# A change to a kernel

A Trainium2 kernel in raw Bass. Each change is traced through the code before it is run; then its result is given, and at the end why.

## The inputs

From the reference program:

~~~python
D_MODEL = 1024
BATCH = 1
SEQ = 256
DEPTH = 2
GRID_W = 64
CTX_LEN = 256
N_MIXERS = 2
N_RET_LAYERS = (DEPTH + 1) // 2
N_DIFF_LAYERS = DEPTH // 2
RET_HEADS = 4
RET_DK = D_MODEL // RET_HEADS
RET_DV = 2 * RET_DK
RET_CHUNK = 128
RET_IN = 2 * RET_HEADS * RET_DK + 3 * RET_HEADS * RET_DV
DIFF_HEADS = 8
DIFF_D = D_MODEL // (2 * DIFF_HEADS)
DIFF_Q_BLOCK = 128
FFN_HIDDEN = ((8 * D_MODEL // 3 + 127) // 128) * 128
CONV_W = 3
ROPE_BASE = 10000.0
EPS = 1e-6
DEPTH_2 = 1
HEAD_DIM = 64
N_HEADS_A = 8
N_HEADS_B = 8
D_A = N_HEADS_A * HEAD_DIM
D_B = N_HEADS_B * HEAD_DIM
N_IDX_HEADS = 8
IDX_DIM = 64
D_RNN = 512
N_RNN_BLOCKS = 8
RNN_BLOCK = D_RNN // N_RNN_BLOCKS
CONV_WIDTH = 4
LRU_C = 8.0
D_FF = 4 * D_MODEL
MOBA_BLOCK = 256
MOBA_TOPK = 3
DSA_MAX_TOPK = 256
Q_BLOCK = 128
N_BUCKETS = 32
MAX_DISTANCE = 128
N_BRANCHES = 3
N_ATTN_HEADS = N_HEADS_A + N_HEADS_B
NEG = -1e30
D_IN = sum(IN_SPLITS)
IN_OFFSETS = tuple(int(o) for o in np.cumsum(IN_SPLITS)[:-1])
def setup_inputs(seed=0):
    out = dict(first_inputs(seed))
    for name, value in second_inputs(seed + 1).items():
        if name != "x":
            out[name + "_2"] = value
    return out
def setup_inputs(seed=0):
    import zlib
    import numpy as np
    out = dict(_drawn_inputs(seed))
    spreads = {}
    factors = {'diff_lq1': 2.963,
     'diff_lk1': 4.29,
     'diff_lq2': 2.922,
     'diff_lk2': 3.953,
     'ffn_conv_b': 5.168,
     'b_r_2': 8.0,
     'b_i_2': 4.522}
    for name, (base, spread) in spreads.items():
        noise = np.random.default_rng([zlib.crc32(name.encode()), seed]).standard_normal(out[name].shape)
        drawn = base * np.exp(spread * noise) if base else spread * noise
        out[name] = __import__('jax').numpy.asarray(drawn.astype(out[name].dtype))
    for name, factor in factors.items():
        out[name] = (out[name] * factor).astype(out[name].dtype)
    return out
~~~

## The kernel

This version passes the check below. Parts that the changes do not touch are left out, as marked.

~~~python
import math
from contextlib import ExitStack
import numpy as np
import concourse.bass as bass
from concourse import mybir
ALU = mybir.AluOpType
ACT = mybir.ActivationFunctionType
AX = mybir.AxisListType
F32 = mybir.dt.float32
F32R = mybir.dt.float32r
BF16 = mybir.dt.bfloat16
P = 128
D = 1024
KD = D // P
SEQ, CTX = 256, 256
TOK = SEQ + CTX
# ... lines 17 to 29 left out
SLOTS = 4
# ... lines 31 to 40 left out
    half = width // 2
# ... lines 42 to 104 left out
MIXG0, MLPG0, CW0, CB0, BR0, BI0, LAM0, SUB0 = 64, 72, 80, 96, 100, 104, 108, 112
# ... lines 106 to 111 left out
    def mark(self, ins, sem):
        ins.then_inc(sem, 1)
        self.n[sem.name] = self.n.get(sem.name, 0) + 1
        self.last = sem
    def settle(self):
        if self.last is not None:
            self.eng.wait_ge(self.last, self.value(self.last))
# ... lines 119 to 128 left out
        self.base, self.i, self.per, self.start = 0, None, 0, 0
    def now(self):
        return self.base if self.i is None else self.base + self.i * self.per
    def next(self):
        v = self.now()
        self.base += 1
        return v
# ... lines 136 to 143 left out
def build(nc, a, out):
    ctx = ExitStack()
    with ctx:
# ... lines 147 to 155 left out
        uh = sb("uh", [P, KD, TOK], F32R)
        ul = sb("ul", [P, KD, TOK], F32R)
# ... lines 158 to 161 left out
        res = sb("res", [P, 4, D])
# ... lines 163 to 172 left out
        acol = sb("acol", [P, 2, 8])
        st = sb("st", [P, 80])
# ... lines 175 to 184 left out
        ps = ctx.enter_context(nc.psum_tensor("ps", [P, 8, 512], F32))
# ... lines 186 to 212 left out
        xn = area(8, 4, D)
        ptmp = area(0, 4, 512)
        gb = area(44, 2, D)
        gn = area(52, D)
# ... lines 217 to 276 left out
        normed = ptmp.rearrange("p b (c n) -> p (b c) n", c=2)
# ... lines 278 to 303 left out
        hi_done = sem("hi_done")
        lo_done = sem("lo_done")
        ak_hi, ak_lo = sem("ak_hi"), sem("ak_lo")
        unit_used = sem("unit_used")
        turned = sem("turned")
        act_evac = sem("act_evac")
        emptied = sem("emptied")
        act_own = sem("act_own")
        vec_own = sem("vec_own")
# ... lines 313 to 333 left out
        rows_done, tile_done = sem("rows_done"), sem("tile_done")
        h_ready = sem("h_ready")
        rms_done = sem("rms_done")
        rstd_ready = sem("rstd_ready")
        xn_vec = sem("xn_vec")
        acol_ready = sem("acol_ready")
        u_half = sem("u_half")
        half_done, y_squared = sem("half_done"), sem("y_squared")
        u_high = sem("u_high")
        u_low = sem("u_low")
# ... lines 344 to 378 left out
        gain_loaded, out_ready = sem("gain_loaded"), sem("out_ready")
# ... lines 380 to 384 left out
        S_MIX = S_UP1 + 11 + 6
        S_MUP = S_MIX + 16 + 3 + 2
        @block.sync
        def _(sp):
            S = Count()
            def load(parts):
                s = S.next()
                for j in range(SLOTS):
                    sp.wait_ge(lo_done, s * SLOTS + (j - SLOTS + 1))
# ... lines 394 to 398 left out
            def cols(w, c0, n=512):
# ... lines 400 to 414 left out
            sp.dma_start(res[:, 0:2, :], a["x"][0].rearrange("(t p) n -> p t n", p=P)).then_inc(rows_in[0], 16)
            sp.dma_start(res[:, 2:4, :], a["ctx"][0].rearrange("(t p) n -> p t n", p=P)).then_inc(rows_in[1], 16)
# ... lines 417 to 500 left out
        def _(pe):
# ... lines 502 to 512 left out
            def units(fresh=False):
                s = S.next()
                for j in range(SLOTS):
                    pe.wait_ge(lo_done, s * SLOTS + (j + 1))
                    if fresh:
                        pe.wait_ge(u_low, SLOTS * (turned_norms[0] - 1) + (j + 1))
                    yield j
            def step_tokens(tiles, n=512, skip=lambda t: 0, fresh=False):
                hb = open_group()
                for j in units(fresh):
# ... lines 523 to 529 left out
                    mm.then_inc(unit_used, 1)
            def step_features(n, fresh=False):
                hb = open_group()
                for j in units(fresh):
# ... lines 534 to 539 left out
                    mm.then_inc(unit_used, 1)
# ... lines 541 to 553 left out
            def step_down(bank0, tiles, first, last, late=True, kt=None, half=False, src=None, finish=False, apart=False):
# ... lines 555 to 558 left out
                for p, some in enumerate(passes):
# ... lines 560 to 562 left out
                    for j in range(SLOTS):
                        if p == 0:
                            pe.wait_ge(lo_done, s * SLOTS + (j + 1))
                            if late:
                                pe.wait_ge(ak_lo, x * SLOTS + (j + 1))
                        for t in some:
                            if kt is None:
# ... lines 570 to 576 left out
                        if p == len(passes) - 1:
                            mm.then_inc(unit_used, 1)
                        elif j == SLOTS - 1:
                            mm.then_inc(rows_done, 1)
            def finish_apart(bank0, tiles):
                for c in range(2):
                    for j in range(SLOTS):
# ... lines 584 to 586 left out
                        if c:
                            mm.then_inc(unit_used, 1)
                        elif j == SLOTS - 1:
                            mm.then_inc(half_done, 1)
            def turn_rows(batch, n, loads):
                pe.wait_ge(rows_loaded[batch], 16 * loads)
                begin_row()
                pe.transpose(ps[:, side, 0:n], rows[0:n, batch, :], ident[0:n, 0:n]).then_inc(turned, 1)
            row_groups = Count()
            def begin_row():
                G.next()
                if row_groups.next():
                    pe.wait_ge(emptied, row_groups.now() - 1)
            turned_norms = [0]
            def turn_normed(ahead, first, second):
                halves = [open_group()]
# ... lines 603 to 609 stand in the diff
                    turn(0, 0, f)
                keep_clock(ps[:, halves[0] + 3, 384:TOK], first)
                halves.append(open_group())
                for f in range(4, KD):
                    turn(1, 0, f)
                keep_clock(ps[:, halves[0] + 3, 384:TOK], second)
                for f in range(KD):
                    if f % 4 == 0:
                        pe.wait_ge(xn_vec, n + 1 + f // 4)
                    mm = turn(f // 4, 1, f)
                    if f % 2:
                        mm.then_inc(turned, 1)
# ... lines 622 to 647 left out
            def turn_table():
# ... lines 649 to 651 left out
                pe.matmul(ps[0:16, side, 0:384], tab, hot, start=True, stop=True).then_inc(turned, 1)
            def qk_product(half, j, k, m, c, n):
                f, o = 2 * j + k, k * 512 + m * P
                return three(ps[:, half + m, c:c + n], wh[:, j, o:o + P], wl[:, j, o:o + P], uh[:, f, c:c + n], ul[:, f, c:c + n],
                             f == 0 and c == 0, f == KD - 1)
            def dense_first(half):
                G.next()
                S.next()
                for j in range(SLOTS):
                    pe.wait_ge(lo_done, j + 1)
                    for z in range(2):
                        pe.wait_ge(part_low, 2 * j + z + 1 if j == 0 else 2 * j + 2)
                        for i in range(4):
# ... lines 665 to 671 left out
                            if z and i == 3:
                                mm.then_inc(unit_used, 1)
# ... lines 674 to 699 left out
            def dense_tokens(half):
                G.next()
                base = S.next() * SLOTS
                for j in range(SLOTS):
                    pe.wait_ge(lo_done, base + j + 1)
# ... lines 705 to 709 left out
                    mm.then_inc(unit_used, 1)
                    yield j
            def dense_qk(half):
                G.next()
                base = S.next() * SLOTS
                for j in range(SLOTS):
                    pe.wait_ge(lo_done, base + j + 1)
# ... lines 717 to 719 left out
                    mm.then_inc(unit_used, 1)
# ... lines 721 to 838 left out
            def project_rows(half, part):
                for s in range(RH):
                    x = A.next()
                    base = S.next() * SLOTS
                    for j in range(SLOTS):
                        pe.wait_ge(lo_done, base + j + 1)
# ... lines 845 to 851 left out
                        mm.then_inc(unit_used, 1)
# ... lines 853 to 876 left out
            def dense_features(half, passes=((0, TOK),), fresh=0):
# ... lines 878 to 881 left out
                for x, (c, n) in enumerate(passes):
                    for j in range(SLOTS):
                        pe.wait_ge(lo_done, base + j + 1)
# ... lines 885 to 892 left out
                        if x == len(passes) - 1:
                            mm.then_inc(unit_used, 1)
# ... lines 895 to 920 left out
            def project(nt, steps, late=True, src=None, half=False, kt=0, apart=False):
                halves = [open_group() for _ in range(nt // 2)]
# ... lines 923 to 937 left out
            def project_parts(x_half, c_half):
                bank0 = lambda t: (x_half, c_half)[t // 2] + 2 * (t % 2)
                x, base = A.next(), S.next() * SLOTS
                for tiles in ((0, 1), (2, 3)):
                    open_group()
                    for j in range(SLOTS):
                        pe.wait_ge(lo_done, base + j + 1)
# ... lines 945 to 949 left out
                        if tiles[0]:
                            mm.then_inc(unit_used, 1)
# ... lines 952 to 959 left out
                for tiles in ((0,), (1,), (2, 3)):
                    for j in range(SLOTS):
                        pe.wait_ge(lo_done, base + j + 1)
# ... lines 963 to 967 left out
                        if tiles[0] == 2:
                            mm.then_inc(unit_used, 1)
                        elif j == SLOTS - 1:
                            mm.then_inc((tile_done, rows_done)[tiles[0]], 1)
# ... lines 972 to 1035 left out
            def project_qk(i):
# ... lines 1037 to 1047 left out
                for x, tiles in enumerate(passes):
                    for j in range(SLOTS):
                        pe.wait_ge(lo_done, base + j + 1)
# ... lines 1051 to 1060 left out
                        if x == len(passes) - 1:
                            mm.then_inc(unit_used, 1)
                        yield SLOTS * x + j
            def project_v(i):
# ... lines 1065 to 1069 left out
                for j in units():
# ... lines 1071 to 1077 left out
                    mm.then_inc(unit_used, 1)
# ... lines 1079 to 1092 left out
            def heads_apart(units):
                for c in range(2):
                    for j in units:
# ... lines 1096 to 1098 left out
                        if c:
                            mm.then_inc(unit_used, 1)
                        elif j == units[-1]:
                            mm.then_inc(half_done, 1)
            def project_heads():
# ... lines 1104 to 1106 left out
                for s in range(2):
                    base = S.next() * SLOTS
                    for half in (range(0, 2), range(2, 4)):
                        apart = s == 1 and half[0] == 2
                        for z in ((0,), (1,)) if apart else ((0, 1),):
# ... lines 1112 to 1114 left out
                            for j in half:
                                pe.wait_ge(lo_done, base + j + 1)
# ... lines 1117 to 1124 left out
                                if 1 in z:
                                    mm.then_inc(unit_used, 1)
                                elif j == 3:
                                    mm.then_inc(rows_done, 1)
# ... lines 1129 to 1168 left out
                step_features(SEQ)
            S.leave(5)
            G.leave(5)
            step_features(SEQ)
            project(2, 6, half=True, apart=True)
            turned_norms[0] += 1
            tiles_half = open_group()
# ... lines 1176 to 1183 stand in the diff
            def mix_first():
                g = G.next()
# ... lines 1186 to 1196 stand in the diff
                            f = 2 * j + k
                            mm = three(ps[:, half + t, :], uh[:, f, t * P:(t + 1) * P], ul[:, f, t * P:(t + 1) * P],
                                       unit_h[:, k * 512:(k + 1) * 512], unit_l[:, k * 512:(k + 1) * 512], f == 0, f == KD - 1)
                        if t:
                            mm.then_inc(unit_used, 1)
                        elif j == 2:
                            turn_tile(1)
            keep_clock(ps[:, tiles_half + 3, 384:TOK], 5)
            turn_tile(0)
            keep_clock(ps[:, tiles_half + 3, 384:TOK], 12)
            mix_first()
            def mix_step(kind, fresh=False):
# ... lines 1209 to 1211 left out
                for j in units(fresh):
                    for k in range(2):
                        f = 2 * j + k
                        if kind == "f":
                            for m in range(4):
                                o = k * 512 + m * P
                                mm = three(ps[:, half + m, 0:SEQ], wh[:, j, o:o + P], wl[:, j, o:o + P],
                                           uh[:, f, 0:SEQ], ul[:, f, 0:SEQ], f == 0, f == KD - 1)
                        elif kind == "kw":
                            mm = three(ps[0:72, half, 0:SEQ], wh[:, j, k * 72:(k + 1) * 72], wl[:, j, k * 72:(k + 1) * 72],
                                       uh[:, f, 0:SEQ], ul[:, f, 0:SEQ], f == 0, f == KD - 1)
                        else:
                            for t in range(2):
                                mm = three(ps[:, half + t, :], uh[:, f, t * P:(t + 1) * P], ul[:, f, t * P:(t + 1) * P],
                                           wh[:, j, k * 512:(k + 1) * 512], wl[:, j, k * 512:(k + 1) * 512], f == 0, f == KD - 1)
                    mm.then_inc(unit_used, 1)
# ... lines 1228 to 1364 left out
            def rows_by_tile(half, lh8, ll8, kt, first, last, done, apart=False):
                base = S.next() * SLOTS
                for t in range(2):
# ... lines 1368 to 1370 left out
                    for j in range(SLOTS):
                        pe.wait_ge(lo_done, base + j + 1)
# ... lines 1373 to 1376 left out
                        if t:
                            mm.then_inc(unit_used, 1)
                        elif j == SLOTS - 1:
                            mm.then_inc(done, 1)
                        yield t, j
            def tile_apart(half, lh8, ll8, kt):
                for c in range(2):
                    for j in range(SLOTS):
                        mm = three(ps[:, half + 2 + c, :], lh8[:, kt + j, P:2 * P], ll8[:, kt + j, P:2 * P],
                                   wh[:, j, c * 512:(c + 1) * 512], wl[:, j, c * 512:(c + 1) * 512], False, j == SLOTS - 1)
                        if c:
                            mm.then_inc(unit_used, 1)
                        elif j == SLOTS - 1:
                            mm.then_inc(half_done, 1)
# ... lines 1391 to 1428 left out
        def _(act):
            T = Track(act)
            W, S, Q = Count(), Count(), Count()
            par = Count()
            A = Count()
            norms = [0]
            def split(size=UNIT, late=None, n=0, units=range(SLOTS)):
                s = W.next() if units[-1] == SLOTS - 1 else W.now()
                if late:
                    A.next()
                for j in units:
                    act.wait_ge(raw_loaded[j], s * 32 + 32)
                    if not (isinstance(s, int) and s == 0):
                        act.wait_ge(unit_used, s * SLOTS + (j - SLOTS + 1))
                    T.mark(act.activation(wh[:, j, 0:size], raw[:, j, 0:size], ACT.Copy), hi_done)
                    if late:
                        T.mark(act.activation(ah[:, j, 0:n], late(j), ACT.Copy), ak_hi)
            def step_full():
# ... lines 1447 to 1449 left out
                act.wait_ge(unit_used, S.next() * SLOTS + SLOTS)
                return half
            def group_full():
                half = 4 * (par.base % 2)
                par.next()
                T.settle()
                act.wait_ge(turned, Q.next() + 1)
                return half
# ... lines 1458 to 1481 left out
            def split_rows(part, s, units):
                W.next() if units[-1] == SLOTS - 1 else None
                step = S_RETO + RH * part + s
                for j in units:
                    act.wait_ge(raw_loaded[j], step * 32 + 32)
                    act.wait_ge(unit_used, step * SLOTS + (j - SLOTS + 1))
# ... lines 1488 to 1493 left out
            def rms(tiles, src, width, cols, waits=None):
# ... lines 1495 to 1515 left out
            def norm_first():
                rms_parts[0] += 1
                if rms_parts[0] > 1:
                    act.wait_ge(rstd_ready, rms_parts[0] - 1)
                T.mark(rms((0,), lambda t: res[:, t, :], D, (0, 4)), rms_done)
            def norm_second():
                rms_parts[0] += 1
                for c in range(2):
                    wait_residual(1 + c)
                    if c == 0:
                        act.wait_ge(rstd_ready, rms_parts[0] - 1)
# ... lines 1527 to 1530 left out
            rms_parts = [0]
            def prep():
                norms[0] += 1
                act.wait_ge(acol_ready, norms[0])
                for q in range(SLOTS):
                    if q % 2 == 0:
                        hb = group_full()
                    else:
                        act.wait_ge(turned, Q.next() + 1)
# ... lines 1540 to 1544 left out
                    act.wait_ge(u_half, halves[0])
# ... lines 1546 to 1548 left out
            def start_late(src, n, done):
                if done:
                    act.wait_ge(emptied, done)
# ... lines 1552 to 1556 left out
            halves = [0]
# ... lines 1558 to 1589 left out
            act.wait_ge(acol_ready, norms[0])
# ... lines 1591 to 1596 left out
            act.wait_ge(acol_ready, norms[0])
# ... lines 1598 to 1600 left out
            for n in (2, 3):
# ... lines 1602 to 1604 left out
                act.wait_ge(acol_ready, norms[0])
# ... lines 1606 to 1704 left out
            def split_ahead(units):
                s = W.next() if units[-1] == SLOTS - 1 else W.now()
                act.wait_ge(lo_done, (S_DIF - 1) * SLOTS + 1)
# ... lines 1708 to 1710 left out
            def split_behind(units):
                s = W.next() if units[-1] == SLOTS - 1 else W.now()
                act.wait_ge(unit_used, S_DIF * SLOTS)
# ... lines 1714 to 1724 left out
            act.wait_ge(unit_used, (S_RETO + RH) * SLOTS)
# ... lines 1726 to 1735 left out
            act.wait_ge(acol_ready, norms[0])
# ... lines 1737 to 1757 left out
            def rows_full(part):
                if part == 0:
                    projections[0] += 1
                    act.wait_ge(rows_done, projections[0] + 1)
                else:
                    act.wait_ge(unit_used, S.now() * SLOTS)
            def finish_rows():
# ... lines 1765 to 1771 left out
                act.wait_ge(half_done, projections[0])
# ... lines 1773 to 1796 left out
            for i in range(11):
                if i == 0:
                    act.wait_ge(unit_used, S_UP0 * SLOTS)
# ... lines 1800 to 1830 left out
            act.wait_ge(rows_done, 1)
# ... lines 1832 to 1835 left out
            act.wait_ge(acol_ready, norms[0])
# ... lines 1837 to 1845 left out
            act.wait_ge(unit_used, S_DIF * SLOTS)
# ... lines 1847 to 1972 left out
            shift0[0] = None
            def split_first(units):
                act.wait_ge(lo_done, (S_MIX - 1) * SLOTS + 1)
                for j in units:
                    act.wait_ge(raw_loaded[j], W.now() * 32 + 32)
                    T.mark(act.activation(first_unit(j)[0], raw[:, j, :], ACT.Copy), hi_done)
# ... lines 1979 to 1987 stand in the diff
            T.settle()
            T.mark(act.activation(junk[:, :], ps[:, hb:hb + 2, :], ACT.Square, scale=float(D) ** -0.5,
                                  accum_out=st[:, 0:1]), y_squared)
            T.settle()
            T.mark(act.activation(st[:, 4:5], st[:, 0:1], ACT.Sqrt, bias=epsc[:, 0:1]), act_evac)
            split_first(range(2, 3))
            act.wait_ge(half_done, projections[0])
            square_half(ps[:, hb + 2, :], 0, y_squared)
            wait_residual(0)
            norm_first()
# ... lines 1998 to 2010 stand in the diff
                T.mark(act.activation(dst[:, 0:2, :], ps[:, hb:hb + 2, 0:SEQ], ACT.Copy), act_evac)
            def read_values(dst):
                hb = step_full()
                T.mark(act.activation(dst, ps[:, hb, :], ACT.Copy), act_evac)
            def read_gate(c):
                hb = step_full()
# ... lines 2017 to 2027 left out
            def take_turned(n, half):
                act.wait_ge(prob_turned, n + 1)
                T.mark(act.activation(pts[:, 0:1024].rearrange("p (b n) -> p b n", b=2), ps[:, half:half + 2, :], ACT.Copy), pts_act)
            def take_values(n, bank):
                act.wait_ge(mix_valued, n + 1)
                T.mark(act.activation(ah8[:, 2 * n:2 * n + 2, :], ps[:, bank, :].rearrange("p (x n) -> p x n", x=2), ACT.Copy), yab_hi)
# ... lines 2034 to 2042 left out
            def take_merged(t, half):
                act.wait_ge(mg_turned, t + 1)
                T.mark(act.activation(uh[:, :, SEQ + t * P:SEQ + (t + 1) * P],
                                      ps[:, half + 2 * t:half + 2 * t + 2, :].rearrange("p b (x n) -> p (b x) n", x=4), ACT.Copy, scale=0.5), mg_hi)
# ... lines 2047 to 2061 left out
            T.mark(act.activation(xcp, ps[:, hb:hb + 4, 0:SEQ], ACT.Copy), act_evac)
# ... lines 2063 to 2206 left out
        def _(vec):
            T = Track(vec)
            W, S, Q, par, E = Count(), Count(), Count(), Count(), Count()
            norms = [0]
            def split(size=UNIT, late=None, n=0, units=range(SLOTS)):
                s = W.next() if units[-1] == SLOTS - 1 else W.now()
                x = A.next() if late else None
                for j in units:
                    vec.wait_ge(hi_done, s * SLOTS + (j + 1))
                    T.mark(vec.tensor_tensor(wl[:, j, 0:size], raw[:, j, 0:size], wh[:, j, 0:size], ALU.subtract), lo_done)
                    if late:
                        vec.wait_ge(ak_hi, x * SLOTS + (j + 1))
                        T.mark(vec.tensor_tensor(al[:, j, 0:n], late(j), ah[:, j, 0:n], ALU.subtract), ak_lo)
            def step_full():
# ... lines 2221 to 2223 left out
                vec.wait_ge(unit_used, S.next() * SLOTS + SLOTS)
                return half
            def group_full():
                half = 4 * (par.base % 2)
                par.next()
                T.settle()
                vec.wait_ge(turned, Q.next() + 1)
                return half
            def tick(sem):
                T.settle()
                T.mark(vec.memset(spare[:, :], 0.0), sem)
# ... lines 2235 to 2315 left out
            def norm_rows(t, parts):
                rms_parts[0] += 1
                vec.wait_ge(rms_done, rms_parts[0])
                T.mark(vec.reciprocal(st[:, 8 + t:9 + t], st[:, 4 + t:5 + t]), rstd_ready)
                T.settle()
                for o in parts:
                    T.mark(vec.tensor_scalar(xn[:, t, o], res[:, t, o], st[:, 8 + t:9 + t], None, ALU.mult), xn_vec)
            rms_parts, highs = [0], [0]
            whole, parted = (slice(0, D),), (slice(0, 512), slice(512, D))
            def row_scales(gain0, scale0):
                if scale0 is None:
                    ins = vec.tensor_copy(acol[:, 0, :], gcol[:, gain0:gain0 + 8])
                else:
                    ins = vec.scalar_tensor_tensor(out=acol[:, 0, :], in0=mcols(0, scale0, 8), scalar=1.0,
                                                   in1=gcol[:, gain0:gain0 + 8], op0=ALU.add, op1=ALU.mult)
                T.mark(ins, acol_ready)
            def prep(scale0):
# ... lines 2333 to 2336 left out
                def low(q):
                    highs[0] += 1
                    T.settle()
                    vec.wait_ge(u_high, highs[0])
# ... lines 2341 to 2343 left out
                vec.wait_ge(turned, Q.next() + 1)
                apply_odd(1, hb)
                low(0)
                vec.wait_ge(u_high, highs[0] + 1)
# ... lines 2348 to 2352 left out
                vec.wait_ge(turned, Q.next() + 1)
# ... lines 2354 to 2486 left out
            for h in range(RH):
# ... lines 2488 to 2541 left out
                if h < RH - 1:
                    vec.wait_ge(p_high, 2 * h + 1)
                    T.mark(vec.tensor_tensor(pfl[:, :], pf, pfh[:, :], ALU.subtract), p_low)
                    vec.wait_ge(p_high, 2 * h + 2)
                    T.mark(vec.tensor_tensor(pbl[:, 768:1280], pb[:, 768:1280], pbh[1][:, :], ALU.subtract), vec_own)
                    T.mark(vec.tensor_tensor(pbl[:, 0:768], pb[:, 0:768], pbh[0][:, :], ALU.subtract), p_low)
# ... lines 2548 to 2578 left out
            def project(source, n, nt, gate_dmas):
                T.settle()
                split(512, lambda j: source(4 + j // 2), n)
                with vec.Fori(0, 3) as i:
                    W.enter(i, 1)
                    A.enter(i, 1)
                    T.enter(i, {lo_done: 4, ak_lo: 4})
# ... lines 2586 to 2591 left out
                S.base += 6
            def take_gates(nt, dmas):
                if gates[0] == 0:
                    vec.wait_ge(x_loaded, 16)
                    vec.wait_ge(ctx_loaded, 16)
                gates[0] += 16 * dmas
                vec.wait_ge(gate_loaded, gates[0])
# ... lines 2599 to 2607 stand in the diff
                                         gb[:, 0, o].rearrange("p (c n) -> p c n", c=n), ALU.mult), done)
            def add_gated(t, parts):
                act_read()
                T.settle()
                own(vec.reciprocal(st[:, 8 + t:9 + t], st[:, 4 + t:5 + t]))
                for o in parts:
                    T.mark(vec.scalar_tensor_tensor(out=res[:, t, o], in0=ytmp[:, t, o], scalar=st[:, 8 + t:9 + t],
                                                    in1=res[:, t, o], op0=ALU.mult, op1=ALU.add), h_ready)
            def finish_rows(gain0, scale0):
                half = 4 * (par.next() % 2)
                gate_y(half, 0, whole[0], vec_own)
                add_gated(0, whole)
                gate_y(half + 2, 1, parted[0], vec_own)
                norm_rows(0, whole)
                gate_y(half + 3, 1, parted[1], emptied)
                add_gated(1, parted)
                row_scales(gain0, scale0)
                split(units=range(0, 1))
                norm_rows(1, parted)
# ... lines 2627 to 2644 left out
            def split_ahead(units):
                s = W.next() if units[-1] == SLOTS - 1 else W.now()
                for j in units:
                    vec.wait_ge(hi_done, s * SLOTS + (j + 1))
                    h, l = ahead_unit(j)
                    T.mark(vec.tensor_tensor(l, raw[:, j, :], h, ALU.subtract), lo_done)
            def gate_row(n, half):
                vec.wait_ge(y_rms, n + 1)
                t = n % 4
                own(vec.reciprocal(st[:, 48 + t:49 + t], st[:, 44 + t:45 + t]))
# ... lines 2655 to 2660 left out
                T.mark(vec.tensor_tensor(res[:, t, :], res[:, t, :], x, ALU.add), h_done)
# ... lines 2662 to 2693 left out
            for i in range(11):
                if i == 0:
                    vec.wait_ge(unit_used, S_UP0 * SLOTS)
# ... lines 2697 to 2743 left out
            vec.wait_ge(unit_used, S_DIF * SLOTS)
# ... lines 2745 to 2869 left out
            with vec.Fori(0, 5) as i:
                for c, n in ((W, 2), (S, 2), (par, 2), (F, 2), (E, 2)):
                    c.enter(i, n)
                T.enter(i, {lo_done: 8, emptied: 2, vec_own: 6, ffn_conv: 2})
# ... lines 2874 to 2880 left out
            split(units=range(0, 3))
            start_late(lambda j: hid2[:, j, :], SEQ)
            split(units=range(3, 4))
            read_ffn(20, SEQ)
            project(lambda k: hid2[:, k, :], SEQ, 2, 2)
            def split_first(units):
                for j in units:
# ... lines 2888 to 2921 stand in the diff
                close()
            def read_values(dst):
                hb = step_full()
                T.mark(vec.tensor_copy(dst, ps[:, hb + 1, :]), vec_own)
                close()
            def pick(rounds):
                for _ in range(rounds):
# ... lines 2929 to 2944 left out
            def biased(n, half):
# ... lines 2946 to 2955 left out
                tick(mix_taken)
            def masked(n):
                e1, e0 = logits(n)
                T.settle()
                T.mark(vec.tensor_tensor(e1, e1, maskb[:, 1, :].unsqueeze(1).to_broadcast([P, 4, SEQ]), ALU.add), vec_own)
                T.mark(vec.tensor_tensor(e0, e0, maskb[:, 0, 0:P].unsqueeze(1).to_broadcast([P, 4, P]), ALU.add), vec_own)
# ... lines 2962 to 2970 left out
            def normalise(n):
# ... lines 2972 to 2974 left out
                own(vec.reciprocal(st[:, c + 8:c + 16], st[:, c + 8:c + 16]))
                T.mark(vec.tensor_tensor(e1, e1, st[:, c + 8:c + 12].unsqueeze(2).to_broadcast([P, 4, SEQ]), ALU.mult), vec_own)
                T.mark(vec.tensor_tensor(e0, e0, st[:, c + 12:c + 16].unsqueeze(2).to_broadcast([P, 4, P]), ALU.mult), prob_ready)
# ... lines 2978 to 2980 left out
            def take_values(n, bank):
                vec.wait_ge(yab_hi, n + 1)
                T.mark(vec.tensor_tensor(al8[:, 2 * n:2 * n + 2, :], ps[:, bank, :].rearrange("p (x n) -> p x n", x=2),
                                         ah8[:, 2 * n:2 * n + 2, :], ALU.subtract), yab_lo)
# ... lines 2985 to 3139 left out
            def take_merged(t, half):
                vec.wait_ge(mg_hi, t + 1)
                cols = slice(SEQ + t * P, SEQ + (t + 1) * P)
# ... lines 3143 to 3164 left out
            tick(emptied)
            par.base += 1
            def add_plain(t, c, n):
                T.settle()
                o = slice(c * 512, (c + n) * 512)
                T.mark(vec.tensor_tensor(res[:, t, o].rearrange("p (c n) -> p c n", c=n), res[:, t, o].rearrange("p (c n) -> p c n", c=n),
# ... lines 3171 to 3174 left out
            vec.wait_ge(rows_done, 4)
            add_plain(0, 0, 2)
            vec.wait_ge(half_done, 3)
            add_plain(1, 0, 1)
            norm_rows(0, whole)
            row_scales(MLPG0, None)
            vec.wait_ge(unit_used, S.now() * SLOTS)
            add_plain(1, 1, 1)
            tick(emptied)
            split(units=range(0, 1))
            norm_rows(1, parted)
# ... lines 3186 to 3192 left out
            with vec.Fori(0, 3) as i:
                for c, n in ((W, 2), (S, 2), (par, 2), (E, 2)):
                    c.enter(i, n)
                T.enter(i, {lo_done: 8, emptied: 2})
# ... lines 3197 to 3204 left out
            T.settle()
            with vec.Fori(0, 7) as i:
                W.enter(i, 1)
                A.enter(i, 1)
                T.enter(i, {lo_done: 4, ak_lo: 4})
                split(UNIT, lambda j: hid3[:, i * 4 + (4 + j), :], SEQ)
            W.leave(7)
# ... lines 3212 to 3218 stand in the diff
                T.mark(vec.tensor_tensor(fout[:, t, o], res[:, t, o], gn[:, o], ALU.mult), vec_own)
            def by_root(t, parts):
                vec.wait_ge(rms_done, rms_parts[0] + 1 + t)
                own(vec.reciprocal(st[:, 8 + t:9 + t], st[:, 4 + t:5 + t]))
                for o in parts:
                    T.mark(vec.tensor_scalar(fout[:, t, o], fout[:, t, o], st[:, 8 + t:9 + t], None, ALU.mult), out_ready)
            vec.wait_ge(rows_done, 5)
            add_plain(0, 0, 2)
            by_gain(0, whole[0])
            vec.wait_ge(half_done, 4)
            add_plain(1, 0, 1)
            by_root(0, whole)
            by_gain(1, parted[0])
            vec.wait_ge(unit_used, S.now() * SLOTS)
            add_plain(1, 1, 1)
            by_gain(1, parted[1])
            by_root(1, parted)
        @block.gpsimd
        def _(pool):
# ... lines 3238 to 3244 left out
            def load_residual():
                pool.dma_start(res[:, 0:2, :], a["x"][0].rearrange("(t p) n -> p t n", p=P)).then_inc(x_loaded, 16)
                pool.dma_start(res[:, 2:4, :], a["ctx"][0].rearrange("(t p) n -> p t n", p=P)).then_inc(ctx_loaded, 16)
# ... lines 3248 to 3253 left out
            load_rows(1, [a["norm_g"], a["norm_mix_g_2"], a["norm_mlp_g_2"], a["conv_w_2"], a["conv_b_2"],
# ... lines 3255 to 3261 left out
            for z, name in enumerate(("ret_decay_f", "ret_decay_b")):
                pool.dma_start(lgt[:, 0, 4 * z:4 * z + 4], a[name].to_broadcast([P, RH])).then_inc(decay_loaded, 16)
            def load_gates(l, conds, part, gain):
                for c in range(conds):
                    pool.dma_start(gb[:, c, :], mods[l, c, part * D:(part + 1) * D].unsqueeze(0).to_broadcast([P, D])).then_inc(gate_loaded, 16)
                pool.dma_start(gn, a["norm_g"][l, gain].unsqueeze(0).to_broadcast([P, D])).then_inc(gate_loaded, 16)
            def load_mods(u):
# ... lines 3269 to 3272 left out
                pool.dma_start(aring[:, u % 2, :], a["ada_w"][l].rearrange("(k p) n -> k p n", p=P)[k][:, n * D:(n + 1) * D]).then_inc(ada_loaded[u % 2], 16)
            def store_gate(q):
                l, n = MODS[q]
                pool.wait_ge(gate_kept, GATES.index(q) + 1)
                pool.dma_start(bass.AP(mods.tensor, mods.offset + l * 12 * D + n * D, [[6 * D, 2], [P, 8], [1, P]]),
                               grow).then_inc(ada_stored, 16)
            def store_rows(piece):
# ... lines 3280 to 3282 left out
                pool.dma_start(zrow[:, r:r + P // 16, :], zst.unsqueeze(1).to_broadcast([2 * NH, P // 16, 384])).then_inc(zrow_stored, 16)
# ... lines 3284 to 3286 left out
            for u in range(8 * len(MODS)):
# ... lines 3288 to 3292 left out
                if u == 57:
                    pool.wait_ge(unit_used, (S_RETO + 2) * SLOTS)
# ... lines 3295 to 3297 left out
                if u == 61:
                    pool.wait_ge(unit_used, S_UP0 * SLOTS + 1)
                    pool.wait_ge(ada_stored, 16 * 2)
                    load_gates(0, 2, 5, 3)
            store_gate(9)
            pool.wait_ge(ada_stored, 16 * 4)
            for z, name in enumerate(("diff_lq1", "diff_lq2", "diff_lk1", "diff_lk2")):
                pool.dma_start(lamq[:, z, :], a[name].to_broadcast([P, DD])).then_inc(kdif_loaded, 16)
            pool.wait_ge(unit_used, S_DIF * SLOTS + 1)
# ... lines 3307 to 3312 stand in the diff
                for half in range(2):
                    pool.dma_start(wri[64 * half:64 * half + 64, z, :, :],
                                   a[name][0].rearrange("(m b) c d -> b c m d", b=2)[half]).then_inc(mix_loaded, 16)
            pool.dma_start(causal, a["k_causal"].rearrange("p (t n) -> p t n", t=2)).then_inc(causal_loaded, 16)
            for n in range(4):
                if n >= 2:
# ... lines 3319 to 3322 left out
            pool.wait_ge(unit_used, S_MUP * SLOTS + 1)
            pool.dma_start(gn, a["final_norm_g_2"].unsqueeze(0).to_broadcast([P, D])).then_inc(gain_loaded, 16)
def kernel(**inputs):
# ... lines 3326 to 3333 left out
    out = nc.dram_tensor("out_x", (1, SEQ, D), F32, kind="ExternalOutput").ap()
# ... lines 3335 to 3337 left out
~~~

## The check

Each version is built for the chip and then run in the instruction-level simulator with its race detector on. The run must end, and the outputs must be finite and agree with the reference within bounds. A version can fail by a data race, a semaphore race, a deadlock, NaN or inf, wrong values, a read of memory that it has not written, or a refusal by the build. The simulator fills memory that was never written with NaN and refuses most reads of bytes that still belong to an earlier tile.

## Change 1, to the kernel above

~~~diff
--- before.py
+++ after.py
@@ -603,7 +603,7 @@
                 turned_norms[0] += 1
                 def turn(half, t, f):
                     return pe.transpose(turned_tile(halves[half], f, t * P, (t + 1) * P), xn[:, t, f * P:(f + 1) * P], ident[:, :])
-                n = 3 * turned_norms[0] - 2
+                n = 3 * turned_norms[0] - 2 + turned_norms[0] // 3
                 keep_clock(ps[:, halves[0] + 3, 384:TOK], ahead)
                 pe.wait_ge(xn_vec, n)
                 for f in range(4):
@@ -1176,8 +1176,8 @@
             def turn_tile(t):
                 n = 3 * turned_norms[0] - 2
                 for f in range(KD):
-                    if f == 0 or t and f == 4:
-                        pe.wait_ge(xn_vec, n + (1 + f // 4 if t else 0))
+                    if f % 4 == 0:
+                        pe.wait_ge(xn_vec, n + 2 * t + f // 4)
                     mm = pe.transpose(ps[:, tiles_half + 2 * t + f // 4, (f % 4) * P:(f % 4 + 1) * P], xn[:, t, f * P:(f + 1) * P], ident[:, :])
                     if f % 4 == 3:
                         mm.then_inc(turned, 1)
@@ -1186,11 +1186,11 @@
                 half = 4 * (g % 2)
                 pe.wait_ge(emptied, g - 1)
                 s, low = S.next(), SLOTS * (turned_norms[0] - 1)
-                for t in range(2):
-                    for j in range(SLOTS):
+                for units_of, t in ((range(0, 3), 0), (range(0, 3), 1), (range(3, 4), 0), (range(3, 4), 1)):
+                    for j in units_of:
                         if t == 0:
                             pe.wait_ge(lo_done, s * SLOTS + (j + 1))
-                        if j % 2 == 0:
+                        if j in (0, 2):
                             pe.wait_ge(u_low, low + 2 * t + j // 2 + 1)
                         unit_h, unit_l = first_unit(j) if j < 3 else (wh[:, j, :], wl[:, j, :])
                         for k in range(2):
@@ -1979,9 +1979,8 @@
             def tile_highs(t):
                 cols = slice(t * P, (t + 1) * P)
                 for b in range(2):
-                    halves[0] += 1
-                    act.wait_ge(u_half, halves[0])
-                    T.mark(act.activation(uh[:, 4 * b:4 * b + 4, cols], normed[:, 4 * b:4 * b + 4, cols], ACT.Copy), u_high)
+                    act.wait_ge(turned, Q.next() + 1)
+                    T.mark(act.activation(uh[:, 4 * b:4 * b + 4, cols], ps[:, tiles_half + 2 * t + b, :].rearrange("p (f n) -> p f n", f=4), ACT.Copy), u_high)
             split_first(range(0, 2))
             hb = 4 * (par.next() % 2)
             rows_full(0)
@@ -1998,13 +1997,11 @@
             rows_full(1)
             square_half(ps[:, hb + 3, :], 1, y_squared)
             root_halves(act_evac)
-            par.next()
-            Q.base += 4
-            norms[0] += 1
+            tiles_half = 4 * (par.next() % 2)
             tile_highs(0)
-            split(units=range(3, 4))
             for _ in norm_second():
                 pass
+            split(units=range(3, 4))
             tile_highs(1)
             def read_half(dst):
                 hb = step_full()
@@ -2599,9 +2596,12 @@
                 for k in range(nt // 2):
                     T.mark(vec.tensor_tensor(gb[:, k, :], gb[:, k, :], gn, ALU.mult), vec_own)
             squared = [0]
-            def gate_y(b, t, o, done):
+            def gate_y(b, t, o, done, ready=None):
                 squared[0] += 1
-                vec.wait_ge(y_squared, squared[0])
+                if ready is None:
+                    vec.wait_ge(y_squared, squared[0])
+                else:
+                    vec.wait_ge(*ready)
                 n = (o.stop - o.start) // 512
                 T.settle()
                 T.mark(vec.tensor_tensor(ytmp[:, t, o].rearrange("p (c n) -> p c n", c=n), ps[:, b:b + n, :],
@@ -2888,34 +2888,41 @@
                     vec.wait_ge(hi_done, W.now() * SLOTS + (j + 1))
                     h, l = first_unit(j)
                     T.mark(vec.tensor_tensor(l, raw[:, j, :], h, ALU.subtract), lo_done)
-            def apply_tile(t, hb):
+            def gained_rows(t):
+                rms_parts[0] += 1
+                vec.wait_ge(rms_done, rms_parts[0])
+                T.mark(vec.reciprocal(st[:, 8 + t:9 + t], st[:, 4 + t:5 + t]), rstd_ready)
+                T.settle()
+                for o in parted:
+                    T.mark(vec.scalar_tensor_tensor(out=xn[:, t, o], in0=res[:, t, o], scalar=st[:, 8 + t:9 + t], in1=gn[:, o],
+                                                    op0=ALU.mult, op1=ALU.mult), xn_vec)
+            def tile_low(t, b):
                 cols = slice(t * P, (t + 1) * P)
-                for b in range(2):
-                    if (t, b) != (0, 0):
-                        vec.wait_ge(turned, Q.next() + 1)
-                    T.mark(vec.tensor_tensor(normed[:, 4 * b:4 * b + 4, cols], ps[:, hb + 2 * t + b, :].rearrange("p (f n) -> p f n", f=4),
-                                             acol[:, 0, 4 * b:4 * b + 4].unsqueeze(2).to_broadcast([P, 4, P]), ALU.mult), u_half)
-                T.settle()
-                for b in range(2):
-                    highs[0] += 1
-                    vec.wait_ge(u_high, highs[0])
-                    T.mark(vec.tensor_tensor(ul[:, 4 * b:4 * b + 4, cols], normed[:, 4 * b:4 * b + 4, cols], uh[:, 4 * b:4 * b + 4, cols], ALU.subtract), u_low)
+                highs[0] += 1
+                vec.wait_ge(u_high, highs[0])
+                T.mark(vec.tensor_tensor(ul[:, 4 * b:4 * b + 4, cols], ps[:, tiles_half + 2 * t + b, :].rearrange("p (f n) -> p f n", f=4),
+                                         uh[:, 4 * b:4 * b + 4, cols], ALU.subtract), u_low)
             split_first(range(0, 2))
-            row_scales(MIXG0, None)
             half = 4 * (par.next() % 2)
-            gate_y(half, 0, whole[0], vec_own)
+            gate_y(half, 0, whole[0], vec_own, (rows_done, 3))
             add_gated(0, whole)
-            gate_y(half + 2, 1, parted[0], vec_own)
+            gate_y(half + 2, 1, parted[0], vec_own, (half_done, 2))
             split_first(range(2, 3))
-            norm_rows(0, whole)
-            gate_y(half + 3, 1, parted[1], emptied)
-            hb = group_full()
-            apply_tile(0, hb)
+            vec.wait_ge(gain_loaded, 16)
+            gained_rows(0)
+            gate_y(half + 3, 1, parted[1], vec_own, (unit_used, S_MIX * SLOTS))
+            vec.wait_ge(y_squared, squared[0])
+            tick(emptied)
+            tiles_half = 4 * (par.next() % 2)
+            Q.base += 4
+            tile_low(0, 0)
             add_gated(1, parted)
+            tile_low(0, 1)
+            gained_rows(1)
+            tile_low(1, 0)
+            tile_low(1, 1)
+            tick(emptied)
             split(units=range(3, 4))
-            norm_rows(1, parted)
-            apply_tile(1, hb)
-            tick(emptied)
             def read_half(dst):
                 hb = step_full()
                 T.mark(vec.tensor_copy(dst[:, 2:4, :], ps[:, hb + 2:hb + 4, 0:SEQ]), vec_own)
@@ -3212,7 +3219,7 @@
             A.leave(7)
             T.leave(7)
             S.base += 8
-            vec.wait_ge(gain_loaded, 16)
+            vec.wait_ge(gain_loaded, 32)
             hb = 4 * (par.base % 2)
             def by_gain(t, o):
                 T.settle()
@@ -3307,6 +3314,8 @@
             load_gates(1, 1, 2, 1)
             pool.wait_ge(unit_used, S_UP1 * SLOTS + 1)
             load_gates(1, 1, 5, 3)
+            pool.wait_ge(lo_done, (S_MIX - 1) * SLOTS + 1)
+            pool.dma_start(gn, a["norm_mix_g_2"].to_broadcast([P, D])).then_inc(gain_loaded, 16)
             pool.wait_ge(unit_used, S_MIX * SLOTS + SLOTS)
             pool.wait_ge(zrow_stored, 16 * 16)
             for z, name in enumerate(("w_r_2", "w_i_2")):
~~~

### Trace

1. Hunks in order.
- `turn_normed`: the `xn_vec` base `n` gains `turned_norms[0] // 3`.
- `turn_tile`: waits on `xn_vec` at `n + 2*t + f//4` for f = 0 and 4.
- `mix_first`: order (units 0-2, t0), (0-2, t1), (3, t0), (3, t1); `u_low` waits at j = 0, 2; banks `half + t`.
- `tile_highs`: ScalarE waits on `turned` and copies PSUM `tiles_half + 2t + b` into `uh`.
- ScalarE sequence: new `tiles_half`; `Q.base += 4` and `norms[0] += 1` go; `split` of unit 3 moves after `norm_second`.
- `gate_y`: optional `ready` wait replaces the `y_squared` wait.
- VectorE: `gained_rows` (reads `gn`), `tile_low` (PSUM minus `uh`), `row_scales(MIXG0)` removed, three `gate_y` calls with `ready`, an extra `tick(emptied)`, `split` of unit 3 moved last.
- Final `gain_loaded` wait 16 to 32.
- GpSimd: new DMA of `norm_mix_g_2` into `gn`.

2. `xn_vec` counts. `turn_tile`'s old base `3k - 2` and the new `// 3` term agree if this norm is k = 3; earlier calls lie in left-out lines. With k = 3, n = 7 and 6 increments precede. `gained_rows(0)` gives 7, 8 and `gained_rows(1)` gives 9, 10. The waits are t0: 7, 8; t1: 9, 10, each after the half of `xn` it transposes. The next norm, k = 4: n = 10 + 1 = 11, `norm_rows(0, whole)` gives 11, the parted rows 12, 13, matching `n + 1 + f//4`. For k = 1, 2 the term is 0. The counts close.

3. `turned` and `Q`. `turn_tile` increments at f = 3 and 7, four in all. ScalarE now consumes four through `Q.next()`. VectorE consumed 1 (`group_full`) + 3 before and now does `Q.base += 4`. `par` advances once on both. `row_scales` and ScalarE's `norms[0] += 1` go together, so `acol_ready` stays level; `u_half` marks and `halves[0]` increments go together, four each. `tile_low` reads bank `tiles_half + 2t + b` after `u_high`, which follows ScalarE's read of that bank. Ordered.

4. `emptied`. Old: `gate_y(..., emptied)` and one `tick`, two. New: two ticks. The first tick follows `vec.wait_ge(y_squared, squared[0])`, and `squared[0]` still counts three calls, so it covers the square of bank `hb + 3`. No change in total.

5. `mix_first` accumulation. t0 writes bank `half`, t1 bank `half + 1`; each starts at f = 0 and stops at f = 7. The Trainium skill, "PSUM — Partial Sum Buffer", states that a first matmul clears the written-bits of its own bank only, so the interleaving leaves each group intact. `unit_used` fires at t1 for j = 0, 1, 2, 3, in the old order. `turn_tile(1)` still follows (t0, j = 2). Unit 3 has no `u_low` wait, but j = 2 waited for `low + 2t + 2`, which covers f = 4..7.

6. Cycle question: can the moved splits block? PE (t1, j0) needs `u_low` low+3 from `tile_low(1, 0)`, which needs ScalarE `tile_highs(1)`, behind `norm_second` and ScalarE's `split` of unit 3. That split waits `unit_used >= S_MIX*4 + 0`, met by the projection, and `raw_loaded[3]`, whose load waits on `lo_done` of the previous step. `tile_highs(1)` needs `turned` from `turn_tile(1)`, which needs `gained_rows(1)`, which needs `norm_second`, which needs `add_gated(1)`. VectorE's unit-3 `lo_done` comes last and is needed by PE only at (3, t0), after all t1 units 0-2. No cycle in the printed lines.

7. The `gn` DMA. It waits `lo_done >= (S_MIX-1)*4 + 1`, a VectorE mark in the last step of `project`. The old `gn` is read by `take_gates`; where `project` calls it (lines 2586-2591) is left out. `gained_rows(0)` follows `gain_loaded >= 16`. The final DMA waits `unit_used >= S_MUP*4 + 1`, well after both `gained_rows`, and the final wait becomes 32, so each wait has one meaning. `gate_y` reads `gb`, a different area (44 against 52). `scalar_tensor_tensor` has SBUF operands from partition 0; `tile_low` has one PSUM input. Both are legal.

8. First `gate_y`. ScalarE runs `rows_full(0)`, i.e. `act.wait_ge(rows_done, projections[0] + 1)`, then `act.activation(junk, ps[:, hb:hb + 2, :], ACT.Square, ...)` marked `y_squared`. The printed later waits `rows_done, 4` with `half_done, 3` put this projection at `rows_done` 3 and `half_done` 2, so the `ready` values order VectorE after TensorE correctly. What orders VectorE against ScalarE? In the old code `vec.wait_ge(y_squared, squared[0])` did. Now VectorE waits only `(rows_done, 3)` and `T.settle()` on its own semaphore, then reads `ps[:, half:half + 2, :]`, all 128 partitions. `half` and `hb` come from the same `par` step. The same PE increment releases both engines onto banks `hb` and `hb + 1`. Earlier waits on VectorE (`hi_done` in `split_first(range(0, 2))`) precede the Square in ScalarE's stream. The Trainium skill, "PSUM — Partial Sum Buffer", states that two different engines on one bank and quadrant collide, reads against reads included, and that colliding readers get wrong data. Nothing orders these two reads.

9. Second `gate_y`, bank `half + 2`, waits `(half_done, 2)`. ScalarE does `act.wait_ge(half_done, projections[0])` then `square_half(ps[:, hb + 2, :], ...)`. VectorE's preceding `add_gated(0)` calls `act_read()`, whose body is left out; the matching mark is the Sqrt on `act_evac`, issued before that square. Again an unordered pair on one bank.

10. Third `gate_y`, bank `half + 3`, waits `(unit_used, S_MIX*SLOTS)`. ScalarE's `rows_full(1)` waits `unit_used >= S.now()*SLOTS`, then squares bank `hb + 3`. VectorE's last wait on ScalarE is `rms_done` from `norm_first`, which precedes that square. The `y_squared` wait comes after the read and guards only the tick. A third unordered pair.

11. Write hazards around those reads: PE rewrites the banks only after `emptied`, which follows the three VectorE reads by `T.settle()` and the squares by `y_squared`. `ytmp` and `st` keep their waits (`act_read`, `rms_done`). These close, leaving the read pairs.

12. Weighing. Counts, accumulation groups and the `gn` reload hold as far as printed; the place of `take_gates` is one unseen point. The fault met first is step 8: ScalarE's Square and VectorE's multiply read banks `hb`, `hb + 1` with no semaphore between them, unordered on every schedule, repeated in steps 9 and 10. The forecast is a PSUM bank conflict reported as a data race; a pass would require the check to tolerate read against read in one bank.

Verdict before the run: it fails with a data race (chance of passing: 27 in 100).

### Result

The version failed with a data race.

~~~text
PsumBankConflict: PSUM bank conflict (core 0): DVE READ(ps) and the earlier Activation READ(ps) both use PSUM bank 4, partitions 0-31, and nothing orders them: the earlier instruction is Activation instruction #737 and engine DVE is only synchronized with Activation instructions through #736.
Prior Instruction I-11316 : ACT Activation wait:S[hi_done]>=274 out=[dt.bfloat16@junk_set:[[1024, 128], [1, 1024]], dt.float32@st_set:[[80, 128], [1, 1]]] in=[dt.float32@ps_set+2048:[[4096, 128], [1, 1024]], 0, 0.03125, 0] func=ActivationFunctionType.Square  update:S[y_squared]++1
Current Instruction I-14340 : DVE TensorTensor wait:S[lo_done]>=274 out=[dt.float32@arena_set+15360:[[20224, 128], [1, 1024]]] in=[dt.float32@ps_set+2048:[[4096, 128], [1, 1024]], dt.float32@arena_set+11264:[[20224, 128], [1, 1024]]] op=AluOpType.mult  update:S[vec_own]++1
~~~

## Trying a fix

Step 8 found this fault. ScalarE's prior I-11316 is the Square marked `y_squared`; VectorE's current I-14340 is the first `gate_y`, on bank 4, partitions 0-31. VectorE is synchronized through #736, one short of #737. Steps 9 and 10 name the same slip, mended here too.

~~~diff
--- before.py
+++ after.py
@@ -2597,10 +2597,7 @@
                     T.mark(vec.tensor_tensor(gb[:, k, :], gb[:, k, :], gn, ALU.mult), vec_own)
             squared = [0]
-            def gate_y(b, t, o, done, ready=None):
+            def gate_y(b, t, o, done):
                 squared[0] += 1
-                if ready is None:
-                    vec.wait_ge(y_squared, squared[0])
-                else:
-                    vec.wait_ge(*ready)
+                vec.wait_ge(y_squared, squared[0])
                 n = (o.stop - o.start) // 512
                 T.settle()
@@ -2905,12 +2902,11 @@
             split_first(range(0, 2))
             half = 4 * (par.next() % 2)
-            gate_y(half, 0, whole[0], vec_own, (rows_done, 3))
+            gate_y(half, 0, whole[0], vec_own)
             add_gated(0, whole)
-            gate_y(half + 2, 1, parted[0], vec_own, (half_done, 2))
+            gate_y(half + 2, 1, parted[0], vec_own)
             split_first(range(2, 3))
             vec.wait_ge(gain_loaded, 16)
             gained_rows(0)
-            gate_y(half + 3, 1, parted[1], vec_own, (unit_used, S_MIX * SLOTS))
-            vec.wait_ge(y_squared, squared[0])
+            gate_y(half + 3, 1, parted[1], vec_own)
             tick(emptied)
             tiles_half = 4 * (par.next() % 2)
~~~

Each of the three `gate_y` reads now waits for the matching `y_squared` mark, which follows TensorE's write as well, so the pairs on all four banks are ordered. The three squares precede any ScalarE work that needs the following VectorE result, so no cycle appears. No count changes. The remaining risk is a fault hidden so far: the reload of `gn` against the left-out `take_gates` call, or the moved split of unit 3. A pass is more likely than not. Chance of passing: 77 in 100.

The patched version passed the check.

The pass confirms that waiting on `y_squared` orders each `gate_y` read after its square; the patched version was not run on a chip. One sentence of the try is too broad: the third square comes after `wait_residual(0)` and `norm_first()`, which need VectorE's `add_gated(0)`. That call comes before the third `gate_y` and needs only the first square and the Sqrt, so there is still no cycle. The body of `square_half` is left out, so its `y_squared` mark is taken from its argument. The patch cures the fault and adds no further order. It gives up the `ready` waits, and with them any overlap of VectorE's multiply with ScalarE's square. Making the squares wait for VectorE's reads would be another place. No run tested the second and third calls alone.

## Why change 1 failed

The rule comes from the Trainium skill, "PSUM — Partial Sum Buffer": two different engines on one bank and 32-partition quadrant collide, reads against reads included. Before the change, `vec.wait_ge(y_squared, squared[0])` held every `gate_y` until the square had finished. That page reports an error status and mostly wrong data for colliding readers, so on a chip the run can end with that status and wrong values when the two reads overlap in time.

The trace in hindsight. Step 8 decided it, and the result settles step 12's doubt: the check refuses read against read in one bank. The pairs of steps 9 and 10 (`half + 2`, `half + 3`) were not reached in the failing run, and the patched version has neither. Steps 2 (k = 3), 6, 7 (place of `take_gates`) and 9 (`act_read()` body) rested on left-out lines. The patched version keeps the counts, split order and `gn` reload of steps 2, 6 and 7, and its pass shows, for the simulator only, that they hold. It does not fix step 2's k = 3: k = 2 fits the same two formulas (bases 1, 4, then 7 + 1 = 8), so that value stays an assumption.

To carry over. When a change replaces one PSUM reader's wait on another engine by a wait on the TensorE producer, check whether both engines now read the same bank and quadrant with nothing between them; ScalarE and VectorE reads must be ordered too.
